# A change to a kernel

A Trainium2 kernel in raw Bass. Each change is traced through the code before it is run; then its result is given, and at the end why.

## The inputs

From the reference program:

~~~python
D_MODEL = 1024
BATCH = 1
SEQ = 256
DEPTH = 2
GRID_W = 64
CTX_LEN = 256
EPS = 1e-6
F32 = jnp.float32
MLA_HEADS = 4
MLA_Q_RANK = 256
MLA_KV_RANK = 128
MLA_NOPE = 64
MLA_ROPE = 32
MLA_V = 64
MLA_QK = MLA_NOPE + MLA_ROPE
Q_BLOCK = 128
ROPE_BASE = 10000.0
HG_HEADS = 4
HG_DK = 64
HG_DV = 64
ML_HEADS = 4
ML_DK = 64
ML_DV = 64
RT_HEADS = 4
RT_DK = 64
RT_DV = 64
CHUNK = 64
N_BRANCH = 4
BRANCH_W = 256
D_FF = 4 * D_MODEL
IN_SIZES = (
    MLA_Q_RANK, MLA_KV_RANK, MLA_ROPE,
    HG_HEADS * HG_DK, HG_HEADS * HG_DV, HG_HEADS * HG_DK, HG_HEADS * HG_DK, HG_HEADS * HG_DV,
    ML_HEADS * ML_DK, ML_HEADS * ML_DK, ML_HEADS * ML_DV, ML_HEADS * ML_DV, 4 * ML_HEADS,
    RT_HEADS * RT_DK, RT_HEADS * RT_DK, RT_HEADS * RT_DV, RT_HEADS * RT_DV,
    N_BRANCH * D_MODEL,
)
IN_WIDTH = sum(IN_SIZES)
kernel_name = 'hybrid_mla_hgrn2_mlstm_retention_dit'
~~~

The reference program's inputs, by name, type and shape:

~~~text
x: float32 [1, 256, 1024]
c: float32 [1, 1024]
ctx: float32 [1, 256, 1024]
c_ctx: float32 [1024]
w_mod: float32 [2, 1024, 6144]
b_mod: float32 [2, 6144]
norm1_g: float32 [2, 1024]
norm2_g: float32 [2, 1024]
w_in: float32 [2, 1024, 7856]
mla_qa_g: float32 [2, 256]
mla_kva_g: float32 [2, 128]
w_uq: float32 [2, 256, 384]
w_ukv: float32 [2, 128, 512]
mla_qn_g: float32 [2, 96]
mla_kn_g: float32 [2, 96]
hg_lb_raw: float32 [2, 256]
hg_norm_g: float32 [2, 64]
ml_gate_b: float32 [2, 16]
ml_norm_g: float32 [2, 64]
rt_decay_logit: float32 [2, 2, 4]
rt_norm_g: float32 [2, 64]
w_branch: float32 [2, 4, 256, 1024]
w_out: float32 [2, 1024, 1024]
w_ff1: float32 [2, 1024, 4096]
w_ff2: float32 [2, 4096, 1024]
~~~

## The kernel

This version passes the check below. Parts that the changes do not touch are left out, as marked.

~~~python
from contextlib import ExitStack
import concourse.bass as bass
from concourse import mybir
ALU = mybir.AluOpType
ACT = mybir.ActivationFunctionType
F32 = mybir.dt.float32
F32R = mybir.dt.float32r
BF16 = mybir.dt.bfloat16
U16 = mybir.dt.uint16
AX_X = mybir.AxisListType.X
P = 128
D = 1024
KD = D // P
LAT = 256
T = 512
DEPTH = 2
# ... lines 17 to 21 left out
ROTATING = 6
CONSTS = 5
MERGES = [(l, n, m) for l in range(DEPTH) for n in (2 - 1, 2, 3, 0) for m in range(KD)]
SLOTS = 3
SLOT = KD * 256 + 2 * 256
IN_COLS = {
    "ql": (0, 256), "kv": (256, 416),
    "hq": (416, 672), "hv": (672, 928), "hff": (928, 1184), "hfb": (1184, 1440), "hg": (1440, 1696),
# ... lines 30 to 43 left out
    def up(self, event):
        self.count += 1
        self.events[event] = self.count
        return self.sem, 1
    def at(self, event):
        return self.sem, self.reached.get(event, 1)
# ... lines 50 to 63 left out
    at = [HG, ML, RT, MLA].index(n)
    return [key for j in range(4) for key in [("gate", l, n, j)] + extra(l, "gate", 4 * at + j)]
def weight_plan():
    plan = []
    for l in range(DEPTH):
        plan += [("mod", l, b) for b in range(8)] if l == 0 else []
        plan += [("in", l, n) for n in ("hff", "hfb", "hq", "hv", "hg", "mq", "mk", "mv", "mo", "mg",
# ... lines 71 to 80 left out
MODS = [key for key in weight_plan() if key[0] == "mod"]
# ... lines 82 to 90 left out
for _n, _w in (("ident", 128), ("ones", 128), ("blk", 128), ("upto", 128), ("from", 128), ("rotm", 128),
               ("rotr", 128), ("eps", 1)):
# ... lines 93 to 99 left out
def build(nc, io, reached):
    with ExitStack() as ctx:
        def sb(name, cols, dt=F32):
            return ctx.enter_context(nc.sbuf_tensor(name, [P, cols], dt))
# ... lines 104 to 107 left out
        X = sb("X", KD * T)[:, :].rearrange("p (k t) -> p k t", k=KD)
        ring = sb("ring", SLOTS * SLOT)
        tf = sb("tf", NTF)
        tb = sb("tb", NTB, BF16)
        pair_mask = tb[:, TB["pair"][0]:TB["pair"][1]].bitcast(U16)
        par = sb("par", 2 * NPAR)
        SQ = sb("SQ", 2 * T)[:, :].rearrange("p (a t) -> p a t", a=2)
# ... lines 115 to 121 stand in the diff
        asum = sb("asum", 16)[:, :].rearrange("p (g x) -> p g x", g=2)
        lden = sb("lden", 16)
        cs = sb("cs", 2 * KD * 2)
        modt = sb("modt", 2 * 96)
        coef = sb("coef", 2 * 32)
        lbt = sb("lbt", 16)
        small = sb("small", 256)
        sm = sb("sm", 64)
        with ExitStack() as shared:
            H, OUT, ACC, arena = [shared.enter_context(nc.sbuf_tensor(name, [P, units * T], F32))
                                  for name, units in (("H", KD), ("OUT", 4), ("ACC", KD), ("arena", 45))]
        parts = ctx.enter_context(nc.sbuf_tensor("parts", [P, (2 * KD + 4 + 45) * T], F32R))
        H = H[:, :].rearrange("p (k t) -> p k t", k=KD)
        ACC = ACC[:, :].rearrange("p (k t) -> p k t", k=KD)
        OUT = OUT[:, :].rearrange("p (n j t) -> p n j t", n=2, j=2)
        PS = [ctx.enter_context(nc.psum_tensor(f"ps{b}", [P, T], F32)) for b in range(ROTATING + 2)]
        def unit(i, n=1):
            return arena[:, i * T:(i + n) * T]
        def tab(name, rows=P):
            a, b = TF[name]
            return tf[0:rows, a:b]
# ... lines 143 to 157 left out
        SQUARES = [ACC, H]
# ... lines 159 to 183 left out
        GP = sb("GP", 256)[:, :].rearrange("p (s g) -> p s g", s=4)
        FP = sb("FP", 256)[:, :].rearrange("p (s g) -> p s g", s=4)
# ... lines 186 to 204 left out
        product = signal("product")
# ... lines 206 to 210 left out
        s_mod = signal("modulation")
        s_sil = signal("conditions")
        s_sq = signal("squares")
        s_nrm = signal("normed")
        s_h = signal("mixer_input")
# ... lines 216 to 235 left out
        s_x = signal("residual")
# ... lines 237 to 251 left out
        def sources(key):
# ... lines 253 to 258 left out
            if kind == "gate":
                n, j = key[2], key[3]
                a = KD * (GATES0 + n * D + j * 256)
# ... lines 262 to 275 left out
        for n, key in enumerate(plan):
            slot_count[n % SLOTS] += 16 * len(sources(key))
            ready.append(slot_count[n % SLOTS])
        def weights(pe, key, cols=None):
# ... lines 280 to 282 left out
        def bank_of(name):
            return PS[banks.get(name, 0)]
        def read(eng, name):
            eng.wait_ge(*product.at(name))
            return bank_of(name)
        def freed(name, sig, event):
            new_frees[name] = (sig, event)
# ... lines 290 to 295 left out
        def _(pe):
            turn = [0]
            holder = {}
            def bank(name, fixed=None):
                b = ROTATING + fixed if fixed is not None else turn[0] % ROTATING
                turn[0] += fixed is None
                before = holder.get(b)
                if before is not None and frees:
                    sig, event = frees[before]
                    pe.wait_ge(*signals[sig].at(event))
                holder[b] = name
                new_banks[name] = b
                return PS[b]
# ... lines 309 to 314 stand in the diff
            def proj(l, name, j):
                nt = T if l == 0 else LAT
                a, b = IN_COLS[name]
                w = weights(pe, ("in", l, name))[:, 0:KD * (b - a)].rearrange("p (k c) -> p k c", k=KD)
                key = (name, l, j)
                new_last[("in", l, name)] = key
                if name in ("hv", "mv", "rv"):
                    ps = bank(key)
# ... lines 323 to 326 left out
                elif name == "mg":
                    ps = bank(key)
# ... lines 329 to 337 left out
            def modulation(key):
                _, l, b = key
                n = MODS.index(key)
                for s in range(2):
                    pe.wait_ge(*s_macc.at((key, KD - 1, s)))
                ps = bank(key)
                for j in range(2):
                    for s in range(2):
# ... lines 346 to 365 stand in the diff
                    last = pe.matmul(ps[0:m, s * P:(s + 1) * P], columns[:, s:s + 1].broadcast_to([P, m]),
                                     tab("ident"), start=True, stop=True)
                last.then_inc(*product.up(key))
            def merge(l, n):
                nt = T if l == 0 else LAT
                last_round = 1 if l == 0 else 0
                pe.wait_ge(*(s_oa.at(("copied", n, l, last_round)) if n == MLA else s_og.at(("og", n, l, last_round))))
                for j in range(4):
# ... lines 374 to 381 left out
                    for key in extra(l, "gate", 4 * [HG, ML, RT, MLA].index(n) + j):
                        modulation(key)
            def branch_turn(n, l, g):
                pe.wait_ge(*s_ov.at(("on", n, l, g)))
                ps = bank(("ot", n, l, g))
                for j in range(2):
                    for i in range(2):
                        last = pe.transpose(ps[:, (2 * j + i) * P:(2 * j + i + 1) * P],
                                            RS[:, g, (2 * i + j) * P:(2 * i + j + 1) * P], tab("ident"))
                last.then_inc(*product.up(("ot", n, l, g)))
            def hgrn_level(l, L):
# ... lines 393 to 399 left out
                for c in range(nch):
                    ps = bank(("hl", l, L, c))
# ... lines 402 to 405 left out
            def hgrn_cross(l):
                nseg = 2 if l == 0 else 1
                pe.wait_ge(*s_hd.at(("dec", l, 128)))
                for j in range(2):
                    for d in range(2):
                        ps = bank(("h128", l, j, d))
# ... lines 412 to 422 left out
                for h in range(HEADS):
                    ps = bank(("h256", l, h))
# ... lines 425 to 428 left out
            def hgrn_values(l):
                pe.wait_ge(*s_hx.at(("x256", l, 3)))
                pe.wait_ge(*s_hp.at(("pt", l, 64, 3 if l == 0 else 1)))
                for g in range(2 if l == 0 else 1):
                    ps = bank(("o", HG, l, g), fixed=g)
# ... lines 434 to 448 left out
            def mlstm_rows(l):
                pe.wait_ge(*s_lv.at(("logf", l)))
                ps = bank(("lF", l))
                for s in range(4):
                    for d, seq in ((0, (2, 3, 0, 1)), (1, (3, 2, 1, 0))):
                        before = seq[:seq.index(s)]
                        out = ps[:, s * 8 + d * 4:s * 8 + d * 4 + 4]
                        for i, u in enumerate(before):
                            pe.matmul(out, tab("ones"), logf[:, u, d, :], start=(i == 0), stop=False)
                        last = pe.matmul(out, tab("upto" if d == 0 else "from"), logf[:, s, d, :],
                                         start=not before, stop=True)
                last.then_inc(*product.up(("lF", l)))
                for r, src in enumerate((GP, FP)):
                    pe.wait_ge(*s_lv.at(("cols", l, r)))
                    ps = bank(("lT", l, r))
                    for s in range(4):
                        last = pe.transpose(ps[0:64, s * P:(s + 1) * P], src[:, s, :], tab("ident"))
                    last.then_inc(*product.up(("lT", l, r)))
            def scores3(key, l, k, q, h):
                r = 64 * (h % 2)
                for b in range(3 if l == 0 else 2):
                    ps = bank((key, l, h, b))
# ... lines 471 to 476 left out
            def mlstm(l):
                nt = T if l == 0 else LAT
                pe.wait_ge(*s_lv.at(("rows", l)))
                ps = bank(("lm", l))
                for s in range(nt // P):
                    last = pe.transpose(ps[:, s * 64:(s + 1) * 64], RS[0:64, 1, s * P:(s + 1) * P],
                                        tab("ident", 64)[:, 0:64])
                last.then_inc(*product.up(("lm", l)))
                for h in range(HEADS):
                    for d in range(2):
                        ps = bank(("lM", l, h, d))
                        one = tab("ident")[32 * d:32 * d + 4, 32 * d + h:32 * d + h + 1].broadcast_to([4, P])
                        pe.matmul(ps[:, 0:nt], one, RS[32 * d:32 * d + 4, 0, 0:nt],
# ... lines 490 to 494 left out
            def mlstm_values(l, h):
                for d in range(2):
                    ps = bank(("lo", l, h, d))
# ... lines 498 to 509 left out
            def retention(l):
                pe.wait_ge(*s_pv.at(("rk", l, 1)))
                for x, src in enumerate((RQ, RK)):
                    ps = bank(("rr", l, x))
                    pe.matmul(ps[:, :].rearrange("p (j t) -> p j t", j=2), tab("rotr"), src[:, :, 0:LAT],
                              start=True, stop=True).then_inc(*product.up(("rr", l, x)))
                pe.wait_ge(*s_rv.at(("rot", l, 1)))
                outs = [bank(("o", RT, l, g), fixed=g) for g in range(2 if l == 0 else 1)]
# ... lines 518 to 531 left out
            def mla_heads(l):
# ... lines 533 to 535 left out
                ps = bank(("kvs", l))
                for s in range(4):
                    last = pe.matmul(ps[:, s:s + 1], SQ[:, 0, s * P:(s + 1) * P], tab("ones")[:, 0:1],
# ... lines 539 to 541 left out
                ps = bank(("qls", l))
                for s in range(nq):
                    for j in range(2):
                        last = pe.matmul(ps[:, s:s + 1], SQ[:, j, s * P:(s + 1) * P], tab("ones")[:, 0:1],
                                         start=(j == 0), stop=(j == 1))
                last.then_inc(*product.up(("qls", l)))
                pe.wait_ge(*s_av.at(("rec", l)))
                spread(("kvb", l), aroot[:, 0:4], 4)
                spread(("qlb", l), aroot[:, 4:8], nq)
# ... lines 551 to 556 left out
                for h in range(HEADS):
                    ps = bank(("ak", l, h))
                    pe.matmul(ps[0:64, :], w[:, h, 0, :], AKV, start=True, stop=True)\
                        .then_inc(*product.up(("ak", l, h)))
                for s in range(4):
                    ps = bank(("av", l, s))
# ... lines 563 to 565 left out
                for x in range(2):
                    n = nq if x == 0 else 4
                    pe.wait_ge(*s_aa.at(("hsq", l, x, 3)))
                    ps = bank(("ahs", l, x))
                    for h in range(HEADS):
                        for s in range(n):
                            last = pe.matmul(ps[:, 4 * h + s:4 * h + s + 1], AP_[h][0:QK, s * P:(s + 1) * P],
                                             tab("ones", QK)[:, 0:1], start=True, stop=True)
                    last.then_inc(*product.up(("ahs", l, x)))
                for x in range(2):
                    n = nq if x == 0 else 4
                    pe.wait_ge(*s_av.at(("hrec", l, x)))
                    for h in range(HEADS):
                        c = 8 + 16 * x + 4 * h
                        spread(("ahb", l, x, h), aroot[:, c:c + 4], n, QK)
                for x, src in enumerate((AQ, AK)):
                    for j in range(2):
                        pe.wait_ge(*s_av.at(("hn", l, x, 2 * j + 1)))
                        ps = bank(("ar", l, x, j))
                        pe.matmul(ps[0:QK, :].rearrange("p (j t) -> p j t", j=2), tab("rotm", QK)[:, 0:QK],
                                  src[0:QK, 2 * j:2 * j + 2, 0:LAT], start=True, stop=True)\
                            .then_inc(*product.up(("ar", l, x, j)))
            def mla_scores(l, h, g):
                for i in range(2):
                    q0 = g * LAT + i * P
                    k0 = 0 if g == 0 else LAT
                    ps = bank(("as", l, h, g, i))
                    pe.matmul(ps[:, 0:T - k0], AQ[0:QK, h, q0:q0 + P], AK[0:QK, h, k0:T], start=True, stop=True)\
                        .then_inc(*product.up(("as", l, h, g, i)))
            def mla_values(l, h, g, n):
                s0 = 0 if g == 0 else 2
                for i in range(2):
                    pe.wait_ge(*s_aa.at(("exp", l, h, g, i)))
                    ps = bank(("at", l, h, g, i))
                    for s in range(s0, 4):
                        last = pe.transpose(ps[:, s * P:(s + 1) * P], AP_[2 * (n % 2) + i][:, (s - s0) * P:(s - s0 + 1) * P],
                                            tab("ident"))
                    last.then_inc(*product.up(("at", l, h, g, i)))
            def mla_output(l, h, g, n):
                s0 = 0 if g == 0 else 2
                pe.wait_ge(*s_aa.at(("pt", l, h, g, 1)))
                ps = bank(("o", MLA, l, g), fixed=g) if h == 0 else PS[ROTATING + g]
# ... lines 608 to 610 left out
            def ff_multiply(l, f):
# ... lines 612 to 616 left out
                for j in range(width // P):
                    key = ff_product(l, f, j)
                    ps = bank(key)
# ... lines 620 to 628 left out
                        pe.matmul(ps[:, 0:nt], w_hi[:, k, c], x_lo[:, k, 0:nt], start=False, stop=False)
                        last = pe.matmul(ps[:, 0:nt], w_lo[:, k, c], x_hi[:, k, 0:nt], start=False, stop=(k == kt - 1))
                    last.then_inc(*product.up(key))
            pe.wait_ge(s_const.sem, 16 * CONSTS)
            for l in range(DEPTH):
                nt = T if l == 0 else LAT
# ... lines 635 to 644 stand in the diff
                for j in range(4):
                    proj(l, "hv", j)
                hgrn_level(l, 0)
                for name, j in FILL[0]:
                    proj(l, name, j)
                for L in LEVELS:
# ... lines 651 to 689 left out
                    branch_turn(MLA, l, g)
                merge(l, MLA)
                for b in range(4):
                    w = weights(pe, ("out", l, b))[:, 0:2048].rearrange("p (k c) -> p k c", k=KD)
                    if b == 0:
# ... lines 695 to 704 stand in the diff
        def _(sp):
            def load(n):
                key = plan[n]
                if n >= SLOTS and blocks_last:
                    last = blocks_last[plan[n - SLOTS]]
# ... lines 710 to 719 left out
            sp.dma_start(X, io["x"]).then_inc(s_const.sem, 16)
            sp.dma_start(tb[:, :], io["tables16"]).then_inc(s_const.sem, 16)
            layer = len(plan) // DEPTH
# ... lines 723 to 729 left out
                if plan[n][0] == "ukv":
                    sp.wait_ge(*s_og.at(("og", HG, plan[n][1], 1 if plan[n][1] == 0 else 0)))
                    sp.dma_start(unit(27)[0:QK], io["tables_mla"]).then_inc(s_atab.sem, 16)
            sp.wait_ge(*s_x.at(("x", DEPTH - 1, 1, KD - 1)))
            sp.dma_start(io["out"], X[:, :, 0:LAT]).then_inc(s_out.sem, 16)
# ... lines 735 to 752 stand in the diff
                    for s in range(n // LAT):
                        a = slice(s * LAT, (s + 1) * LAT)
                        last = act.activation((H_HI if w else H)[:, k, a], H[:, k, a], ACT.Identity, bias=shift[:, k, s:s + 1])
                    last.then_inc(*s_h.up(("h", l, w, k)))
            def split_high(l, f):
# ... lines 758 to 765 left out
            def hidden(l, m):
                nt = T if l == 0 else LAT
                ps = read(act, ("f1", l, m))
                freed(("f1", l, m), "hidden_high", ("relu", l, m))
                if m >= 2:
                    act.wait_ge(*s_fp.at(("sq", l, m - 2)))
                r = RS[:, m % 2, 0:nt]
# ... lines 773 to 776 left out
                act.activation(HID_HI[:, m % 16, 0:nt], r, ACT.Square).then_inc(*s_f1.up(("high", l, m)))
            def evac(l, name, j):
                nt = T if l == 0 else LAT
                key = (name, l, j)
                if name in ("hff", "hfb"):
                    ps = read(act, key)
                    r = 0 if name == "hff" else 64
                    for i in range(2):
                        src = ps[64 * i:64 * i + 64, :]
                        act.activation(KT[r:r + 64, 2 * j + i, :], src, ACT.Sigmoid, scale=-1.0)
# ... lines 787 to 803 left out
                freed(key, "projected_scalar", key)
                last.then_inc(*s_pa.up(key))
            def hgrn_cross(l):
                n = T if l == 0 else LAT
                act.wait_ge(*product.at(("hl", l, 64, 3 if l == 0 else 1)))
                for j in range(2):
                    for d in range(2):
                        ps = read(act, ("h128", l, j, d))
                        freed(("h128", l, j, d), "hgrn_cross", ("x128", l, j, d))
# ... lines 813 to 815 left out
                for h in range(HEADS):
                    ps = read(act, ("h256", l, h))
                    freed(("h256", l, h), "hgrn_cross", ("x256", l, h))
                    act.activation(XP2[:, h, :], ps[:, :], ACT.Copy).then_inc(*s_hx.up(("x256", l, h)))
            def branch(n, l):
                rounds = range(2 if l == 0 else 1)
                for g in rounds:
# ... lines 823 to 827 left out
                    act.activation(SQ[:, g, :], src, ACT.Square).then_inc(*s_oa.up(("osq", n, l, g)))
                for g in rounds:
                    act.wait_ge(*s_ov.at(("sum", n, l, g)))
                    act.activation(broot[:, g, :], bsum[:, g, :], ACT.Sqrt, bias=tab("eps"), scale=1.0 / HD)\
                        .then_inc(*s_oa.up(("ort", n, l, g)))
            def merge(l, n):
                nt = T if l == 0 else LAT
                for m in range(KD):
                    ps = read(act, ("gt", l, n, m))
                    freed(("gt", l, n, m), "merge_gate", ("sg", l, n, m))
# ... lines 838 to 842 left out
            def log_sigmoid_parts(a, b, src):
                act.activation(a, src, ACT.Abs).then_inc(*s_la.up(("ls", "abs", act_step[0])))
                act.wait_ge(*s_la.at(("ls", "abs", act_step[0])))
                act.activation(a, a, ACT.Exp, scale=-1.0).then_inc(*s_la.up(("ls", "exp", act_step[0])))
                act.wait_ge(*s_la.at(("ls", "exp", act_step[0])))
                last = act.activation(b, a, ACT.Ln, bias=1.0)
# ... lines 849 to 856 left out
            def mlstm(l):
                nt = T if l == 0 else LAT
                nb = 6 if l == 0 else 4
                ps = read(act, ("lm", l))
                freed(("lm", l), "mlstm_scalar", ("em", l))
                act.activation(EMT[:, 0:nt // P, :], ps[:, 0:nt // 2].rearrange("p (s g) -> p s g", g=64), ACT.Exp,
                               scale=-1.0).then_inc(*s_la.up(("em", l)))
                for h in range(HEADS):
                    for d in range(2):
                        act.wait_ge(*s_lv.at(("dist", l, h, d)))
                        act.activation(LE[d][:, 0:nb, :], LE[d][:, 0:nb, :], ACT.Exp, scale=-1.0)\
                            .then_inc(*s_la.up(("exp", l, h, d)))
            def retention_decays():
                for l in range(DEPTH):
# ... lines 871 to 873 left out
            def retention(l):
                act.wait_ge(s_rtab.sem, 16 * (l + 1))
                act.wait_ge(*s_rv.at(("lgam", l)))
                for h in range(HEADS):
# ... lines 878 to 880 left out
                    act.activation(RD[0], RADF, ACT.Exp, scale=lgam(l, 0, h)).then_inc(*s_ra.up(("e", l, h, 0)))
                    act.activation(RD[1], RADB, ACT.Exp, scale=lgam(l, 1, h)).then_inc(*s_ra.up(("e", l, h, 1)))
            def mla_latents(l):
# ... lines 884 to 889 left out
                freed(("kv", l, 0), "mla_scalar", ("kvsq", l))
                act.activation(SQ[:, 0, :], ps[:, :], ACT.Square).then_inc(*s_aa.up(("kvsq", l)))
                ps = read(act, ("kv", l, 1))
                freed(("kv", l, 1), "mla_scalar", ("rope", l, 3))
                for h in range(HEADS):
                    act.activation(AK[64:96, h, :], ps[0:32, :], ACT.Copy).then_inc(*s_aa.up(("rope", l, h)))
                for j in range(2):
# ... lines 897 to 899 left out
                    freed(("ql", l, j), "mla_scalar", ("qlsq", l, j))
                    act.activation(SQ[:, j, 0:nt], ps[:, 0:nt], ACT.Square).then_inc(*s_aa.up(("qlsq", l, j)))
                ps = read(act, ("kvs", l))
                freed(("kvs", l), "mla_scalar", ("kvrt", l))
                act.activation(aroot[:, 0:4], ps[:, 0:4], ACT.Sqrt, bias=tab("eps"), scale=1.0 / 128)\
                    .then_inc(*s_aa.up(("kvrt", l)))
                ps = read(act, ("qls", l))
                freed(("qls", l), "mla_scalar", ("qlrt", l))
                act.activation(aroot[:, 4:4 + nt // P], ps[:, 0:nt // P], ACT.Sqrt, bias=tab("eps"), scale=1.0 / 256)\
                    .then_inc(*s_aa.up(("qlrt", l)))
            def mla_head_norms(l):
                nt = T if l == 0 else LAT
                act.wait_ge(*s_aa.at(("rope", l, 3)))
                for x in range(2):
                    n = nt if x == 0 else T
                    for h in range(HEADS):
# ... lines 916 to 918 left out
                        act.activation(AP_[h][0:QK, 0:n], (AQ, AK)[x][0:QK, h, 0:n], ACT.Square)\
                            .then_inc(*s_aa.up(("hsq", l, x, h)))
                for x in range(2):
                    ps = read(act, ("ahs", l, x))
                    freed(("ahs", l, x), "mla_scalar", ("hrt", l, x))
# ... lines 924 to 926 left out
                    act.activation(o, i, ACT.Sqrt, bias=tab("eps"), scale=1.0 / QK).then_inc(*s_aa.up(("hrt", l, x)))
            def mla_exp(l, h, g, n):
                w = T if g == 0 else LAT
                for i in range(2):
                    act.wait_ge(*s_av.at(("nmax", l, h, g, i)))
                    ps = bank_of(("as", l, h, g, i))
                    freed(("as", l, h, g, i), "mla_scalar", ("exp", l, h, g, i))
# ... lines 934 to 936 left out
                    act.activation(AP_[c][:, 0:w], ps[:, 0:w], ACT.Exp, bias=sm[:, 52 + c:53 + c], scale=QK ** -0.5,
                                   accum_out=asum[:, g, 4 * i + h:4 * i + h + 1]).then_inc(*s_aa.up(("exp", l, h, g, i)))
            def mla_turned(l, h, g, n):
                s0 = 0 if g == 0 else 2
                for i in range(2):
                    ps = read(act, ("at", l, h, g, i))
                    freed(("at", l, h, g, i), "mla_scalar", ("pt", l, h, g, i))
# ... lines 944 to 954 left out
            for l in range(DEPTH):
                norm(l, 0)
                for name in ("hff", "hfb", "hq"):
# ... lines 958 to 984 left out
                for g in range(2 if l == 0 else 1):
                    ps = read(act, ("ot", MLA, l, g))
                    freed(("ot", MLA, l, g), "branch_raw", ("copied", MLA, l, g))
                    act.activation(OUT[:, MLA % 2, :, g * LAT:(g + 1) * LAT],
                                   ps[:, :].rearrange("p (j t) -> p j t", j=2), ACT.Copy)\
                        .then_inc(*s_oa.up(("copied", MLA, l, g)))
                merge(l, MLA)
                norm(l, 1)
                split_high(l, 1)
                for f in range(FF_STEPS):
# ... lines 995 to 1000 stand in the diff
                        hidden(l, 2 * ff_block(l, f)[2] + 1)
        @block.vector
        def _(dve):
            def norm(l, w):
                n = T if (w == 0 or l == 0) else LAT
                if l == 0 and w == 0:
                    for i in range(4):
# ... lines 1008 to 1027 stand in the diff
                    for s in range(n // LAT):
                        a = slice(s * LAT, (s + 1) * LAT)
                        last = dve.scalar_tensor_tensor(out=H_LO[:, k, a], in0=H[:, k, a],
                                                        scalar=modv[:, l, 24 + k, s:s + 1], in1=H_HI[:, k, a],
                                                        op0=ALU.add, op1=ALU.subtract)
                    last.then_inc(*s_hl.up(("hl", l, k)))
# ... lines 1034 to 1042 left out
            def hidden(l, m):
                nt = T if l == 0 else LAT
                dve.wait_ge(*s_f1.at(("high", l, m)))
                dve.wait_ge(*s_fp.at(("sq", l, m)))
                dve.tensor_tensor(HID_LO[:, m % 16, 0:nt], SG[:, m % 3, 0:nt], HID_HI[:, m % 16, 0:nt], ALU.subtract)\
                    .then_inc(*s_f2.up(("hid", l, m)))
            def mod_sums(key):
                n = MODS.index(key)
                i = place[key]
                w = ring[:, (i % SLOTS) * SLOT:(i % SLOTS) * SLOT + 2048].rearrange("p (k c) -> p k c", k=KD)
                if n >= 2:
                    dve.wait_ge(*product.at(MODS[n - 2]))
                dve.wait_ge(loaded[i % SLOTS].sem, ready[i])
                for k in range(KD):
                    for s in range(2):
                        acc, c = MACC[:, n % 2, s, :], csv[:, 1, k, s:s + 1]
                        if k == 0:
                            last = dve.tensor_scalar(acc, w[:, k, :], c, None, ALU.mult)
                        else:
                            dve.wait_ge(*s_macc.at((key, k - 1, s)))
                            last = dve.scalar_tensor_tensor(out=acc, in0=w[:, k, :], scalar=c, in1=acc,
                                                            op0=ALU.mult, op1=ALU.add)
                        last.then_inc(*s_macc.up((key, k, s)))
                new_last[key] = (key, KD - 1, 1)
            def modulation(key):
                _, l, b = key
                ps = read(dve, key)
                freed(key, "modulation", key)
                dve.tensor_tensor(modv[:, l, 2 * b:2 * b + 2, :], ps[:, 0:4].rearrange("p (m s) -> p m s", s=2),
                                  prm(l, "bmod")[:, 2 * b:2 * b + 2].unsqueeze(2).broadcast_to([P, 2, 2]), ALU.add)\
                    .then_inc(*s_mod.up(key))
                if b in (7, 19):
                    w = b // 12
                    dve.wait_ge(*s_mod.at(key))
                    dve.scalar_tensor_tensor(out=coefv[:, l, w], in0=modv[:, l, 24 * w + 8:24 * w + 16, :], scalar=1.0,
                                             in1=prm(l, ("g1", "g2")[w]).unsqueeze(2).broadcast_to([P, KD, 2]),
                                             op0=ALU.add, op1=ALU.mult).then_inc(*s_mod.up(("coef", l, w)))
                    dve.wait_ge(*s_mod.at(("coef", l, w)))
            def evac(l, name, j):
# ... lines 1082 to 1096 left out
                elif name == "mk":
                    ps = read(dve, key)
                    last = dve.tensor_scalar(LK[:, j, :], ps[:, :], HD ** -0.5, None, ALU.mult)
# ... lines 1100 to 1105 left out
                freed(key, "projected_vector", key)
                last.then_inc(*s_pv.up(key))
            def hgrn_gates(l):
                for name in ("hff", "hfb"):
# ... lines 1110 to 1113 left out
                for h in range(HEADS):
                    dve.tensor_scalar(KT[:, h, :], KT[:, h, :], oml[:, h:h + 1], None, ALU.mult)
                    last = dve.tensor_scalar(FT[:, h, :], FT[:, h, :], oml[:, h:h + 1], lb[:, h:h + 1], ALU.mult, ALU.add)
                last.then_inc(*s_hd.up(("kf", l)))
            def hgrn_place(l, L):
                for c in range(4 if l == 0 else 2):
                    ps = read(dve, ("hl", l, L, c))
                    freed(("hl", l, L, c), "hgrn_probs", ("pt", l, L, c))
                    src = ps[:, :].rearrange("p (h t) -> p h t", h=HEADS)
                    if L == 0:
                        last = dve.tensor_tensor(PT[:, :, c, :], src, tab("ident").unsqueeze(1).broadcast_to([P, 4, P]),
                                                 ALU.mult)
# ... lines 1126 to 1132 left out
            def hgrn_decay0(l):
# ... lines 1134 to 1136 left out
                dve.tensor_tensor(QT[:, :, 0:nt], QT[:, :, 0:nt], FT[:, :, 0:nt], ALU.mult)\
                    .then_inc(*s_hd.up(("dec", l, 1)))
            def hgrn_decay(l, L):
# ... lines 1140 to 1151 left out
                for a, rows, n, side in ((QT, fw, nt, 1), (KT, fw, T, 0), (QT, bw, nt, 0), (KT, bw, T, 1)):
# ... lines 1153 to 1156 left out
                    last = dve.tensor_tensor(v, v, f, ALU.mult)
                if L < 128:
                    f = F_AT[L].rearrange("p h (b two) -> p h b two", two=2)
                    dve.tensor_tensor(F_AT[2 * L], f[:, :, :, 0], f[:, :, :, 1], ALU.mult)\
# ... lines 1161 to 1163 left out
            def branch(n, l):
# ... lines 1165 to 1172 left out
                for g in rounds:
# ... lines 1174 to 1184 left out
                    dve.reciprocal(r, r).then_inc(*s_ov.up(("orc", n, l, g)))
                    dve.wait_ge(*s_ov.at(("orc", n, l, g)))
                    if n != ML:
                        freed(("o", n, l, g), "branch_normed", ("on", n, l, g))
                    dve.tensor_tensor(RS[:, g, :].rearrange("p (x f) -> p x f", f=HD),
                                      src.rearrange("p (x f) -> p x f", f=HD),
                                      r.unsqueeze(2).broadcast_to([P, 8, HD]), ALU.mult)\
                        .then_inc(*s_ov.up(("on", n, l, g)))
                for g in rounds:
# ... lines 1194 to 1200 left out
                    freed(("ot", n, l, g), "branch_gated", ("og", n, l, g))
                    for j in range(2):
                        last = dve.scalar_tensor_tensor(out=OUT[:, n % 2, j, a], in0=ps[:, j * 256:(j + 1) * 256],
                                                        scalar=gain, in1=gate[:, j, a], op0=ALU.mult, op1=ALU.mult)
                    last.then_inc(*s_og.up(("og", n, l, g)))
            def merge(l, n):
                nt = T if l == 0 else LAT
                for m in range(KD):
# ... lines 1209 to 1213 left out
                    freed(("br", l, n, m), "merge_product", ("mp", l, n, m))
                    g = SG[:, MERGES.index((l, n, m)) % 3, 0:nt]
                    dve.tensor_tensor(ACC[:, m, 0:nt] if n == HG else g, ps[:, 0:nt], g, ALU.mult)\
                        .then_inc(*s_mv.up(("mp", l, n, m)))
                    if m % 2:
                        for key in extra(l, "gate", 4 * [HG, ML, RT, MLA].index(n) + m // 2):
                            modulation(key)
            def mlstm_gates(l):
# ... lines 1222 to 1233 left out
                freed(("lF", l), "mlstm_vector", ("cols", l, 0))
# ... lines 1235 to 1242 left out
                freed(("lT", l, 0), "mlstm_vector", ("grow", l))
                dve.tensor_copy(SQ[rows, 0, :], ps[rows, :]).then_inc(*s_lv.up(("grow", l)))
                dve.wait_ge(*s_lv.at(("grow", l)))
                dve.memset(RS[rows, 0, :], 0.0).then_inc(*s_lv.up(("mz", l)))
                dve.wait_ge(*s_lv.at(("mz", l)))
                b, f0 = SQ[32:36, 0, ::-1], SQ[0:4, 0, :]
                dve.tensor_tensor_scan(RS[32:36, 0, ::-1], b, b, 0.0, ALU.max, ALU.max)
                dve.tensor_tensor_scan(RS[0:4, 0, LAT:T], f0[:, LAT:T], f0[:, LAT:T], 0.0, ALU.max, ALU.max)\
                    .then_inc(*s_lv.up(("mc", l)))
                dve.wait_ge(*s_lv.at(("mc", l)))
                dve.tensor_tensor_scan(RS[0:4, 0, 0:LAT], f0[:, 0:LAT], f0[:, 0:LAT], RS[0:4, 0, T - 1:T],
# ... lines 1254 to 1256 left out
                freed(("lT", l, 1), "mlstm_vector", ("rows", l))
                dve.tensor_tensor(RS[rows, 1, :], ps[rows, :], RS[rows, 0, :], ALU.add).then_inc(*s_lv.up(("rows", l)))
            def mlstm(l):
                nt = T if l == 0 else LAT
                nb = 6 if l == 0 else 4
                for h in range(HEADS):
                    for d in range(2):
                        ps = read(dve, ("lM", l, h, d))
                        freed(("lM", l, h, d), "mlstm_vector", ("dist", l, h, d))
                        if h:
                            dve.wait_ge(*product.at(("lo", l, h - 1, d)))
                        for b in range(nb):
# ... lines 1269 to 1272 left out
                    for d in range(2):
                        dve.wait_ge(*s_lp.at(("mask", l, h, d)))
                        for b in range(nb // 2):
                            ps = read(dve, ("lqk", l, h, b))
                            e = LE[d][:, 2 * b:2 * b + 2, :]
                            last = dve.tensor_tensor(e, ps[:, :].rearrange("p (s t) -> p s t", s=2), e, ALU.mult)
                            freed(("lqk", l, h, b), "mlstm_vector", ("prob", l, h, 1))
# ... lines 1280 to 1283 left out
            def mlstm_out(l, h):
                n = 4 if l == 0 else 2
                for d in range(2):
                    ps = read(dve, ("lo", l, h, d))
                    freed(("lo", l, h, d), "mlstm_vector", ("out", l, h, d))
# ... lines 1289 to 1294 left out
                    dve.scalar_tensor_tensor(out=t, in0=den, scalar=-1.0, in1=t, op0=ALU.mult, op1=ALU.max)\
                        .then_inc(*s_lv.up(("den", l, h, d)))
                    dve.wait_ge(*s_lv.at(("den", l, h, d)))
                    dve.reciprocal(t, t).then_inc(*s_lv.up(("rcp", l, h, d)))
# ... lines 1299 to 1305 left out
                    dve.tensor_tensor(out, o[:, :, 0:HD], t.unsqueeze(2).broadcast_to([P, n, HD]), ALU.mult)\
                        .then_inc(*s_lv.up(("out", l, h, d)))
            def retention(l):
                for x, src in enumerate((RQ, RK)):
                    ps = read(dve, ("rr", l, x))
                    freed(("rr", l, x), "retention_vector", ("sin", l, x))
# ... lines 1312 to 1314 left out
                    dve.tensor_tensor(tmp, ps[:, :].rearrange("p (j t) -> p j t", j=2),
                                      RSIN.unsqueeze(1).broadcast_to([P, 2, LAT]), ALU.mult).then_inc(*s_rv.up(("sin", l, x)))
                    dve.tensor_tensor(v, v, RCOS.unsqueeze(1).broadcast_to([P, 2, LAT]), ALU.mult)\
# ... lines 1318 to 1321 left out
                for h in range(HEADS):
# ... lines 1323 to 1325 left out
                    for b in range(3 if l == 0 else 2):
                        ps = read(dve, ("rqk", l, h, b))
                        d = RD[0][:, 512 * (b % 2):512 * (b % 2) + 512]
                        last = dve.scalar_tensor_tensor(out=RPTS[h % 2][:, 2 * b:2 * b + 2, :].rearrange("p s t -> p (s t)"),
                                                        in0=ps[:, :], scalar=HD ** -0.5, in1=d, op0=ALU.mult, op1=ALU.mult)
                        freed(("rqk", l, h, b), "retention_vector", ("prob", l, h))
                    last.then_inc(*s_rv.up(("prob", l, h)))
            def mla_latents(l):
# ... lines 1334 to 1336 left out
                dve.reciprocal(aroot[:, 0:4 + nt // P], aroot[:, 0:4 + nt // P]).then_inc(*s_av.up(("rec", l)))
                ps = read(dve, ("kvb", l))
                freed(("kvb", l), "mla_vector", ("kvn", l))
                dve.scalar_tensor_tensor(out=AKV, in0=AKV, scalar=prm(l, "kva"), in1=ps[:, :],
                                         op0=ALU.mult, op1=ALU.mult).then_inc(*s_av.up(("kvn", l)))
# ... lines 1342 to 1359 left out
            def mla_head_norms(l):
                nt = T if l == 0 else LAT
                for x in range(2):
# ... lines 1363 to 1365 left out
                    dve.reciprocal(r, r).then_inc(*s_av.up(("hrec", l, x)))
                for x in range(2):
                    src = (AQ, AK)[x]
                    n = nt if x == 0 else T
                    for h in range(HEADS):
                        ps = read(dve, ("ahb", l, x, h))
                        freed(("ahb", l, x, h), "mla_vector", ("hn", l, x, h))
                        dve.scalar_tensor_tensor(out=src[0:QK, h, 0:n], in0=src[0:QK, h, 0:n],
                                                 scalar=prm(l, ("qn", "kn")[x], QK), in1=ps[0:QK, 0:n],
                                                 op0=ALU.mult, op1=ALU.mult).then_inc(*s_av.up(("hn", l, x, h)))
# ... lines 1376 to 1401 left out
            def residual(l, product_key, event):
# ... lines 1403 to 1411 left out
                last.then_inc(*s_x.up(event))
# ... lines 1413 to 1424 left out
            dve.tensor_scalar(lbt[:, 12:16], lbt[:, 4:8], -1.0, 1.0, ALU.mult, ALU.add).then_inc(*s_mod.up("oml"))
# ... lines 1426 to 1431 left out
            for l in range(DEPTH):
# ... lines 1433 to 1475 left out
                for f in range(FF_STEPS):
# ... lines 1477 to 1483 left out
                    else:
                        if half[0]:
                            dve.wait_ge(*s_x.at(("half", l, 1, b)))
# ... lines 1487 to 1492 left out
        def _(pool):
# ... lines 1494 to 1517 left out
            def hidden(l, m):
# ... lines 1519 to 1523 left out
                pool.tensor_tensor(SG[:, m % 3, 0:nt], r, r, ALU.mult).then_inc(*s_fp.up(("sq", l, m)))
# ... lines 1525 to 1686 left out
~~~

## The check

Each version is built for the chip and then run in the instruction-level simulator with its race detector on. The run must end, and the outputs must be finite and agree with the reference within bounds. A version can fail by a data race, a semaphore race, a deadlock, NaN or inf, wrong values, a read of memory that it has not written, or a refusal by the build. The simulator fills memory that was never written with NaN and refuses most reads of bytes that still belong to an earlier tile. The race detector takes semaphore waits and drains, with what follows from them, as order. Queue order serves between TensorE's matmuls and transposes, except in the row-tile case below; on another engine it does not order a compute instruction's write after an earlier compute instruction's read, whatever the distance. It also counts as data races, when nothing orders them, two engines on one PSUM bank and 32-partition quadrant, reads included; two matmuls from different row tiles of one tiling mode into one bank and quadrant; and two Pool instructions in which different Q7 cores both read or both write the same 16 partitions, the cores being counted from each operand's start partition. A wait on an engine's compute instruction covers its earlier compute instructions. Most reads of SBUF or PSUM bytes last written under another tensor's name are refused, padding included.

## Change 1, to the kernel above

~~~diff
--- before.py
+++ after.py
@@ -115,7 +115,6 @@
         RS = sb("RS", 2 * T)[:, :].rearrange("p (a t) -> p a t", a=2)
         SG = sb("SG", 3 * T)[:, :].rearrange("p (a t) -> p a t", a=3)
         zero4 = sb("zero4", 4)[:, :]
-        nroot = sb("nroot", 4)
         aroot = sb("aroot", 8 + 32)
         bsum = sb("bsum", 16)[:, :].rearrange("p (g x) -> p g x", g=2)
         broot = sb("broot", 16)[:, :].rearrange("p (g x) -> p g x", g=2)
@@ -309,6 +308,8 @@
             def dense(name, w, cols, rhs, kt, n, m=P, row0=0):
                 ps = bank(name)
                 for k in range(kt):
+                    if name[0] == "hff" and name[2] == 0:
+                        pe.wait_ge(*s_h.at(("h", name[1], 0, k)))
                     last = pe.matmul(ps[row0:row0 + m, 0:n], w[:, k, cols:cols + m], rhs[:, k, 0:n],
                                      start=(k == 0), stop=(k == kt - 1))
                 last.then_inc(*product.up(name))
@@ -346,20 +347,13 @@
                         last = pe.matmul(ps[:, 2 * j + s:2 * j + s + 1], MACC[:, n % 2, s, j * P:(j + 1) * P],
                                          tab("ones")[:, 0:1], start=True, stop=True)
                 last.then_inc(*product.up(key))
-            def norm(l, w):
-                nt = 4 if (w == 0 or l == 0) else 2
-                pe.wait_ge(*s_sq.at(("sq", l, w, KD - 1)))
-                ps = bank(("ss", l, w))
-                for s in range(nt):
-                    for k in range(KD):
-                        last = pe.matmul(ps[:, s:s + 1], SQUARES[w][:, k, s * P:(s + 1) * P], tab("ones")[:, 0:1],
-                                         start=(k == 0), stop=(k == KD - 1))
-                last.then_inc(*product.up(("ss", l, w)))
-                if l == 0 and w == 0:
-                    for key in MODS[2:4]:
-                        modulation(key)
-                pe.wait_ge(*s_nrm.at(("rec", l, w)))
-                spread(("nb", l, w), nroot[:, 0:nt], nt)
+            def norm_sum(l, w, k):
+                n = T if (w == 0 or l == 0) else LAT
+                ps = bank(("ss", l, w), fixed=0) if k == 0 else PS[ROTATING]
+                pe.wait_ge(*s_sq.at(("sq", l, w, k)))
+                last = pe.matmul(ps[:, 0:n], tab("ones"), SQUARES[w][:, k, 0:n], start=(k == 0), stop=(k == KD - 1))
+                if k == KD - 1:
+                    last.then_inc(*product.up(("ss", l, w)))
             def spread(key, columns, nt, m=P):
                 ps = bank(key)
                 for s in range(nt):
@@ -635,10 +629,10 @@
                 rounds = range(2 if l == 0 else 1)
                 for key in MODS[:2] if l == 0 else []:
                     modulation(key)
-                norm(l, 0)
-                for key in MODS[4:8] if l == 0 else []:
+                for k in range(KD) if l == 0 else [KD - 1]:
+                    norm_sum(l, 0, k)
+                for key in MODS[2:8] if l == 0 else []:
                     modulation(key)
-                pe.wait_ge(*s_h.at(("h", l, 0, KD - 1)))
                 for name in ("hff", "hfb", "hq"):
                     for j in range(2):
                         proj(l, name, j)
@@ -695,10 +689,15 @@
                         pe.wait_ge(*s_ma.at(("acc", l, MLA, KD - 1)))
                     for j in range(2):
                         dense(("wo", l, 2 * b + j), w, j * P, ACC, KD, nt)
+                        if b or j:
+                            norm_sum(l, 1, 2 * b + j - 1)
                     new_last[("out", l, b)] = ("wo", l, 2 * b + 1)
-                norm(l, 1)
+                norm_sum(l, 1, KD - 1)
                 for f in range(FF_STEPS):
                     ff_multiply(l, f)
+                    m = f - 3 * KD
+                    if m > 0 and l + 1 < DEPTH:
+                        norm_sum(l + 1, 0, m - 1)
                     for key in extra(l, "ff", f - 1) if f else []:
                         modulation(key)
         @block.sync
@@ -735,18 +734,24 @@
             sp.wait_ge(s_out.sem, 16)
         @block.scalar
         def _(act):
+            def square(l, w, k):
+                n = T if (w == 0 or l == 0) else LAT
+                if l > 0 or w > 0:
+                    act.wait_ge(*s_x.at(("x", l if w else l - 1, 0 if w else 1, k)))
+                act.activation(SQUARES[w][:, k, 0:n], X[:, k, 0:n], ACT.Square, scale=D ** -0.5)\
+                    .then_inc(*s_sq.up(("sq", l, w, k)))
             def norm(l, w):
                 n = T if (w == 0 or l == 0) else LAT
-                for k in range(KD):
-                    if l > 0 or w > 0:
-                        act.wait_ge(*s_x.at(("x", l if w else l - 1, 0 if w else 1, k)))
-                    act.activation(SQUARES[w][:, k, 0:n], X[:, k, 0:n], ACT.Square).then_inc(*s_sq.up(("sq", l, w, k)))
+                for k in range(KD) if w or l == 0 else [KD - 1]:
+                    square(l, w, k)
                     if w == 1 and k == 4:
                         split_high(l, 0)
                 ps = read(act, ("ss", l, w))
-                freed(("ss", l, w), "squares", ("rt", l, w))
-                act.activation(nroot[:, 0:n // P], ps[:, 0:n // P], ACT.Sqrt, bias=tab("eps"), scale=1.0 / D)\
-                    .then_inc(*s_sq.up(("rt", l, w)))
+                freed(("ss", l, w), "squares", ("ln", l, w))
+                r = RS[:, 0, 0:n]
+                act.activation(r, ps[:, 0:n], ACT.Ln, bias=tab("eps")).then_inc(*s_sq.up(("ln", l, w)))
+                act.wait_ge(*s_sq.at(("ln", l, w)))
+                act.activation(r, r, ACT.Exp, scale=-0.5).then_inc(*s_sq.up(("rt", l, w)))
                 shift = modv[:, l, 24 * w:24 * w + KD, :]
                 for k in range(KD):
                     act.wait_ge(*s_nrm.at(("n", l, w, k)))
@@ -995,6 +1000,9 @@
                     first = ff_block(l, f)[0] == "ff1"
                     if first:
                         hidden(l, 2 * ff_block(l, f)[2])
+                    m = f - 3 * KD
+                    if m > 0 and l + 1 < DEPTH:
+                        square(l + 1, 0, m - 1)
                     if f + 2 < FF_STEPS:
                         split_high(l, f + 2)
                     if first:
@@ -1008,20 +1016,17 @@
                         mod_sums(MODS[i])
                         if i:
                             modulation(MODS[i - 1])
-                dve.wait_ge(*s_sq.at(("rt", l, w)))
-                dve.reciprocal(nroot[:, 0:n // P], nroot[:, 0:n // P]).then_inc(*s_nrm.up(("rec", l, w)))
                 if l == 0 and w == 0:
                     for i in range(4, 8):
                         mod_sums(MODS[i])
                         modulation(MODS[i - 1])
                     modulation(MODS[7])
-                ps = read(dve, ("nb", l, w))
-                freed(("nb", l, w), "normed", ("n", l, w, KD - 1))
+                dve.wait_ge(*s_sq.at(("rt", l, w)))
                 for k in range(KD):
                     for s in range(n // LAT):
                         a = slice(s * LAT, (s + 1) * LAT)
                         last = dve.scalar_tensor_tensor(out=H[:, k, a], in0=X[:, k, a], scalar=coefv[:, l, w, k, s:s + 1],
-                                                        in1=ps[:, a], op0=ALU.mult, op1=ALU.mult)
+                                                        in1=RS[:, 0, a], op0=ALU.mult, op1=ALU.mult)
                     last.then_inc(*s_nrm.up(("n", l, w, k)))
                 for k in range(KD) if w else []:
                     dve.wait_ge(*s_h.at(("h", l, w, k)))
~~~

### Trace

1. The hunks, in order.
 - `nroot` is dropped.
 - `dense` gains a wait on `("h", l, 0, k)` for `hff`, j = 0.
 - PE `norm` and its `spread(("nb", ...))` go; `norm_sum` uses `PS[ROTATING]` through `fixed=0`.
 - PE layer start: eight `norm_sum` calls for l = 0, one for l = 1; `MODS[2:8]` follow; the single `s_h` wait goes.
 - PE output loop: `norm_sum(l, 1, 2b+j-1)` after each `wo` but the first, then k = 7.
 - PE FF loop: `norm_sum(l + 1, 0, f - 25)` for f > 24.
 - ACT: `square` is split out with scale `D ** -0.5`; `norm` writes `RS[:, 0]` by Ln and Exp.
 - ACT FF loop: `square(l + 1, 0, f - 25)`.
 - DVE: the reciprocal goes, the `rt` wait moves behind the modulations, and `in1` is `RS[:, 0, a]`.

2. Arithmetic. Square with scale 1/32 gives x²/1024. Stationary `tab("ones")` [128,128] against 512 moving columns puts the whole partition sum in every output row, and k = 0..7 accumulate it. The output is 512 fp32, one bank. Ln adds `eps`, and Exp with scale -0.5 gives (mean + eps)^-0.5. The old path gave the same factor by square root, reciprocal and an identity matmul that spread it. The Ln argument is positive. The value now sits at `RS[p, 0, t]` for every p, which suits slices `a` of 256 columns.

3. The open group in bank 6. Does another `start=True` hit it between k = 0 and k = 7? The Trainium skill's PSUM page says that a first matmul clears the bits of its own bank and written quadrants only. Between the sums come `wo` products or `ff_product`s, taken by `bank(key)` from banks 0..5, and `modulation`, also rotating. Only `fixed=0` or `PS[ROTATING + g]` reach bank 6, and those belong to HG, RT and MLA outputs, outside both windows. The group stays whole.

4. Bank 6 handover. Printed holders run ss(0,0), o HG, o RT, o MLA, ss(0,1), ss(1,0), and so on. `bank` waits on the previous holder's free. `freed(("ss", l, w), "squares", ("ln", l, w))` names the ACT read of the bank; Exp reads SBUF only, so `ln` suffices. For MLA, `if n != ML` records `("on", MLA, l, 0)`. ss(1,0) at f = 25 waits for ln(0,1), long finished. Later k values use `PS[ROTATING]` behind it in PE order.

5. Layer 0 start. PE finishes `MODS[:2]`, then waits on sq(0,0,0..7). ACT supplies these from X; these squares carry no wait on DVE. PE then runs MODS 2 to 7. DVE: `mod_sums(MODS[3])` needs product MODS[1], and `modulation(MODS[2])` needs PE's MODS[2], reachable after the sums. `mod_sums(MODS[7])` needs MODS[5]. `rt` comes from ACT alone after ss. No cycle. Removing two rotating banks moves hff's first bank onto MODS[2]'s, freed by DVE's modulation.

6. Output loop. After wo 1, `norm_sum(0,1,0)` waits on sq 0, which waits on x(0,0,0), the residual of wo 0. After wo 7 comes k = 6, and k = 7 follows the loop. ACT's `split_high(l, 0)` sits after square 4; could its weight wait need a product that PE has not reached? Its slot held the block three earlier in the plan, apparently `("out", l, 1)`, last product wo 3, issued before the sum of k = 3. Lines of the plan are left out, but that distance leaves room.

7. FF loop. The trip f = 25 asks for x(0,1,0); `3 * KD` = 24 suggests that the last eight steps give x blocks 0 to 7, so f = 31 asks for k = 6 and layer 1 supplies k = 7, matching `[KD - 1]` on both engines. At f = 25, ACT's square waits on the residual of f = 24, whose split was issued at f = 22. The split for 26 was issued at f = 24, ahead of this square. PE issues its products for f before waiting, so ACT never waits on something behind PE's wait. All eight `sq` events are made once.

8. ACC during FF. The early squares write ACC at f = 25 to 31 while `parts` overlays the same space. Could they strike split operands or HID parts still read? The aliases are left out. H_HI and H_LO have no use once the ff1 steps end, and x(0,1,0) follows a later PE product, so PE completion order covers them. In the earlier code, square k = 0 also waited only for x(0,1,0) and ran behind `split_high(31)`, with products 30 and 31 possibly still reading their operands. HID or live splits in the first ACC units would already have raced there. The last units cannot be settled from the printed lines. Later splits writing ACC would be a conflict only with such a layout.

9. RS as norm storage, w = 1. Previous readers are PE's transposes of `RS[:, g, ...]`; ACT read `("ot", MLA, l, g)` before this, so they are complete. Next writer is ACT `hidden(l, 0)` to `RS[:, 0]`; ACT has waited on `("n", l, w, k)` through k = 7, covering DVE's reads.

10. RS for l = 1, w = 0. The last readers are the Pool square of hidden and ACT's own HID_HI square. DVE's HID_LO waits on both `s_f1` and `s_fp`, the ff2 products use HID_LO, the residual follows, and ACT waits on that x. Both orders are carried. After w = 0, the branch's DVE writes to RS come behind products that wait on `h`, which waits on `n`. Ln to Exp has its own `("ln", ...)` wait.

11. H. DVE overwrites squares in H for w = 1 only after `rt`, which follows ss and so all eight reads. For l = 1, w = 0 the k = 7 sum is issued after ff step 31, so anything PE read in that space is finished too. `hff` is first in the projection order and waits per k for j = 0; later PE reads stand behind it. The dispatch of `hff` to `dense` is in left-out lines, the plain branch by its shape.

12. Operands. Ln reads PSUM and writes fp32 SBUF. DVE's two SBUF tensor inputs X and RS both start at partition 0, so the skill's hang rule for differing quadrants does not apply.

13. Weighing. No certain fault appears. The riskiest new access is the early square into ACC beside the FF operands; the wait on `("x", 0, 1, k)` closes it for everything last read in ff1. The residue is the unseen alias layout. The forecast is that the check is passed.

Verdict before the run: it passes the check (chance of passing: 82 in 100).

### Result

The version passed the check.

## Why change 1 passed

A near version deadlocked:

~~~text
DeadlockException: Deadlock detected!
simulate(): machine quiescent with 14 timeline(s) still parked — deadlock:
  Core 0: PE waits for ACT, ACT waits for PE.
  Core 0: PE is stuck at I-3544 (Matmult, kernel.py:354): squares (Sem110) is 20 and must be >= 21. ACT I-8275 (Activation, kernel.py:742) would add 1, but comes 12 instructions after I-8259, where ACT is stuck; 19 more instructions would add to it.
  Core 0: ACT is stuck at I-8259 (EventSemaphore, just before kernel.py:766): product (Sem100) is 366 and must be >= 368. PE I-3551 (Matmult, kernel.py:347) would add 1, but comes 5 instructions after I-3544, where PE is stuck; 291 more instructions would add to it.
[cut]
~~~

From that version to this one:

~~~diff
--- before.py
+++ after.py
@@ -735,10 +735,14 @@
         @block.scalar
         def _(act):
+            def square(l, w, k):
+                n = T if (w == 0 or l == 0) else LAT
+                if l > 0 or w > 0:
+                    act.wait_ge(*s_x.at(("x", l if w else l - 1, 0 if w else 1, k)))
+                act.activation(SQUARES[w][:, k, 0:n], X[:, k, 0:n], ACT.Square, scale=D ** -0.5)\
+                    .then_inc(*s_sq.up(("sq", l, w, k)))
             def norm(l, w):
                 n = T if (w == 0 or l == 0) else LAT
-                for k in range(KD):
-                    if l > 0 or w > 0:
-                        act.wait_ge(*s_x.at(("x", l if w else l - 1, 0 if w else 1, k)))
-                    act.activation(SQUARES[w][:, k, 0:n], X[:, k, 0:n], ACT.Square, scale=D ** -0.5).then_inc(*s_sq.up(("sq", l, w, k)))
+                for k in range(KD) if w or l == 0 else [KD - 1]:
+                    square(l, w, k)
                     if w == 1 and k == 4:
                         split_high(l, 0)
@@ -997,4 +1001,7 @@
                     if first:
                         hidden(l, 2 * ff_block(l, f)[2])
+                    m = f - 3 * KD
+                    if m > 0 and l + 1 < DEPTH:
+                        square(l + 1, 0, m - 1)
                     if f + 2 < FF_STEPS:
                         split_high(l, f + 2)
~~~

The place most easily broken is the FF loop of layer 0. There PE now runs `norm_sum(l + 1, 0, m - 1)`, which waits on `s_sq.at(("sq", l, w, k))`. What keeps it right is `square(l + 1, 0, m - 1)` in ACT's own FF loop, in the trip with the same f, with `[KD - 1]` left for the later norm.

The near version has PE's sums in the loop, but ACT makes all eight squares, the seven that these sums need among them, in `norm(1, 0)`, after its loop. Its message shows this. Each norm adds eight squares, `ln` and `rt`, so two norms leave squares at 20, and 21 is the first square of layer 1. PE is stuck there. ACT is stuck earlier in its stream, product 366 of 368, likely in `split_high`. The product it needs comes from PE beyond the parked matmul. Neither queue can skip its wait.

The passing version issues square k, for k = 0 to 6, at f = 25 + k. It waits for x(0,1,k), whose FF product PE issues before its wait on that square. The deciding rule comes from code and message: on an in-order queue, an increment must not stand behind a wait that needs the other side's later work.

The trace in hindsight. The forecast was right. Step 7 decided it: it paired the squares at f = 25 to 31 with k = 0 to 6, left k = 7 to the next norm, and noted that PE issues its products before waiting. Step 6 (slot owner, "apparently"), step 7 (32 FF steps, which x each step yields, what `split_high` waits for), step 8 (aliases in `parts`) and step 11 (`hff` through `dense`) rested on left-out lines. The pass settles, for the simulator, the doubt of step 8 about early squares in ACC and that of step 6 about the split's weight wait. It says nothing of a chip run, which is not run. Step 13 ranked the ACC alias as riskiest, while the near version's fault is the order treated in step 7.

To carry over. When a consumer's waits are moved into an earlier loop on one engine, check that the producer's instructions moved into the matching trips on the other engine, ahead of any wait that needs the consumer's later work.
